# A change to a kernel

A Trainium2 kernel in raw Bass. Each change is traced through the code before it is run; then its result is given, and at the end why.

## The inputs

From the reference program:

~~~python
D_MODEL = 1024
BATCH = 1
SEQ = 1024
DEPTH = 2
DEC_BATCH = 8
DEC_SEQ = 4
PAST_LEN = 8192
PAGE_SIZE = 128
N_EVEN = (DEPTH + 1) // 2
N_ODD = DEPTH // 2
EPS = 1e-6
A_CH = 256
A_CONV = 31
B_HEAD_DIM = 64
B_HPG = 4
B_WINDOWS = (128, 512, 2048)
B_DILATIONS = (1, 4, 16)
B_GROUPS = 3
B_HEADS = B_GROUPS * B_HPG
B_SUB_WINDOW = 128
B_BLOCK = 128
N_BUCKETS = 32
MAX_DISTANCE = 2048
C_CH = 512
C_CONV = 3
D_CH = 512
D_GROUPS = 4
D_GROUP_CH = D_CH // D_GROUPS
D_CHUNK = 128
FFN_HIDDEN = -(-8 * D_MODEL // (3 * 256)) * 256
E_IN = 2 * A_CH + 3 * B_HEADS * B_HEAD_DIM
E_OUT_IN = A_CH + B_HPG * B_HEAD_DIM
O_IN = 3 * C_CH + 2 * D_CH
O_OUT_IN = C_CH + D_CH
kernel_name = "hybrid_confconv_dilattn_shortconv_gmlp_step"
~~~

The reference program's inputs, by name, type and shape:

~~~text
x_prompt: float32 [1, 1024, 1024]
x_sample: float32 [8, 4, 1024]
c_prompt: float32 [1, 1024]
c_sample: float32 [8, 1024]
state_a_conv: float32 [1, 8, 30, 256]
cache_b_kv0: float32 [1, 8, 128, 2, 4, 64]
cache_b_kv1: float32 [1, 8, 512, 2, 4, 64]
cache_b_kv2: float32 [1, 8, 2048, 2, 4, 64]
state_c_conv: float32 [1, 8, 2, 512]
rel_bias_table: float32 [32, 12]
ada_w: float32 [2, 1024, 6144]
ada_b: float32 [2, 6144]
norm_mix_g: float32 [2, 1024]
norm_ffn_g: float32 [2, 1024]
ffn_w_gate_up: float32 [2, 1024, 5632]
ffn_w_down: float32 [2, 2816, 1024]
final_norm_g: float32 [1024]
e_w_in: float32 [1, 1024, 2816]
a_conv_w: float32 [1, 31, 256]
a_conv_b: float32 [1, 256]
a_ln_g: float32 [1, 256]
a_ln_b: float32 [1, 256]
e_w_out: float32 [1, 512, 1024]
o_w_in: float32 [1, 1024, 2560]
c_conv_w: float32 [1, 3, 512]
c_conv_b: float32 [1, 512]
d_ln_g: float32 [1, 512]
d_ln_b: float32 [1, 512]
d_spatial_w: float32 [1, 4, 128, 128]
d_spatial_b: float32 [1, 4, 128]
o_w_out: float32 [1, 1024, 1024]
~~~

## The kernel

This version passes the check below. Parts that the changes do not touch are left out, as marked.

~~~python
from contextlib import ExitStack
from dataclasses import dataclass
import numpy as np
import concourse.bass as bass
from concourse import mybir
F32 = mybir.dt.float32
F32R = mybir.dt.float32r
ALU = mybir.AluOpType
ACT = mybir.ActivationFunctionType
AX_X = mybir.AxisListType.X
P = 128
D_MODEL = 1024
KT = D_MODEL // P
SEQ = 1024
NB, NS = 8, 4
S_TOK = NB * NS
TOK = SEQ + S_TOK
BLK = TOK // 3
LAST = SEQ - 2 * BLK
DILATIONS = (1, 4, 16)
WINDOWS = (128, 512, 2048)
HPG, DH = 4, 64
A_CH, A_CONV = 256, 31
C_CONV = 3
FFN = 2816
GROUPS = FFN // 256
N_BUCKETS, MAX_DISTANCE = 32, 2048
EPS = 1e-6
MASKED = -1e30
REL = 383
EXT_A = A_CONV - 1
EXT_C = C_CONV - 1
ADA_UNITS = 2 * 6 * D_MODEL // 256
V_ADA, V_MIX, V_FFN, V_FIN, V_AW, V_AB, V_ALG, V_ALB, V_CW, V_CB, V_DLG, V_DLB, V_ALL = (
    0, 96, 112, 128, 136, 198, 200, 202, 204, 216, 220, 224, 228)
def t5_bucket(dist):
    n = np.maximum(np.asarray(dist, dtype=np.int64), 0)
    exact = N_BUCKETS // 2
    large = exact + (np.log(np.maximum(n, 1) / exact) / np.log(MAX_DISTANCE / exact)
                     * (N_BUCKETS - exact)).astype(np.int32)
    return np.where(n < exact, n, np.minimum(large, N_BUCKETS - 1)).astype(np.int32)
def shape_constants():
    ident = np.eye(P, dtype=np.float32)
    rel = 255 - np.arange(REL)
    ok = (rel >= 0) & (rel <= P)
    prompt = np.zeros((N_BUCKETS + 1, 3, REL), np.float32)
    for g, d in enumerate(DILATIONS):
        prompt[t5_bucket(rel * d)[ok], g, np.nonzero(ok)[0]] = 1.0
        prompt[N_BUCKETS, g, ~ok] = MASKED
# ... lines 50 to 59 left out
    for g in (1, 2):
        dist = np.concatenate([(P - j) * DILATIONS[g], np.zeros(S_TOK, np.int64)])
        onehot[t5_bucket(dist), 3 + g, np.arange(160)] = 1.0
    mask[:, 0, :P] = np.where(j[None, :] >= row_s[:, None], 0.0, MASKED)
    mask[:, 0, P:] = np.where((col_b[None] == row_b[:, None]) & (col_s[None] <= row_s[:, None]), 0.0, MASKED)
    own = (col_b[None] == row_b[:, None]) & (col_s[None] == row_s[:, None])
    mask[:, 1:, P:] = np.where(own, 0.0, MASKED)[:, None]
    return {"ident": ident, "rel_prompt": prompt, "rel_sample": onehot, "mask_sample": mask, "row_step": steps,
            "pair_sum": np.tile(np.eye(S_TOK, 9, dtype=np.float32), (4, 1))}
@dataclass(eq=False)
class Item:
    kind: str
    raw: int = None
    unit: int = None
    big: int = None
    misc: int = None
    weights: str = ""
    col: int = 0
    role: str = ""
    layer: int = 0
    gate: int = 0
    src: str = ""
    slot: int = 0
    ready: int = 0
    first: int = None
    g: int = None
    i: int = 0
    j: int = None
    n: int = 0
    which: object = 0
    nt: int = 0
    taps: tuple = ()
    k: int = 0
    k_tiles: list = None
    vec: int = 0
    c: int = 0
# ... lines 96 to 98 left out
    x: int = 0
    v: int = 0
    new: int = 0
    qk: object = None
    tr: dict = None
    pv: object = None
    kt: int = 0
    rows: int = 0
    tp: int = 0
    tn: int = 0
    tok: int = 0
    out: int = 0
def key_tiles(g, sb):
    return 2 if (g == 0 and sb > 0) or (g == 1 and sb % 2 == 1) else 1
def make_plan():
    n = {"unit": 0, "big": 0, "misc": 0, "norm": 0}
    def take(what, count=1):
        n[what] += count
        return n[what] - count
    items = []
    ada_units, ada_open = [], []
    def ada_out():
        while ada_open:
            items.append(Item("ada_out", k=ada_open.pop().k, misc=take("misc")))
    def ada():
        ada_out()
        if len(ada_units) < ADA_UNITS:
            ada_units.append(Item("ada", k=len(ada_units), misc=take("misc")))
            ada_open.append(ada_units[-1])
            items.append(ada_units[-1])
    def dense(kind, weights, col, **kw):
        items.append(Item(kind, weights=weights, col=col, unit=take("unit"),
                          big=take("big", 2 if kind == "project" else 8), **kw))
    items.append(Item("setup", vec=take("misc"), c=take("misc"), ext=take("misc")))
# ... lines 133 to 137 left out
    def norm(layer, which):
        items.append(Item("norm", layer=layer, which=which, n=take("norm"), big=take("big")))
# ... lines 140 to 144 left out
    for g in range(3):
        for j, role in enumerate("qkv"):
            if g == 2 and role == "v":
                items.append(Item("ln_sum", which="a", nt=2))
            dense("project", "e_w_in", 2 + 3 * j + g, role=role, g=g)
            if tap < A_CONV and role != "v":
                last_tap = min(A_CONV, tap + (6 if role == "q" else 5))
                items.append(Item("conv", taps=(tap, last_tap)))
                tap = last_tap
        k_tiles = {0: [7], 1: [1, 3, 5, 7], 2: list(range(8))}[g]
        items.append(Item("tokens", g=g, v=take("misc", 8), new=take("misc"), k_tiles=k_tiles,
                          k=take("misc", len(k_tiles))))
        qk, tr, pv = {}, {}, {}
        for i in range(16 + 3):
# ... lines 159 to 171 left out
            if g == 2 and i == 12:
                items.append(Item("sample_load"))
    while len(ada_units) < ADA_UNITS:
        ada()
    ada_out()
    items.append(Item("x_back"))
    items.append(Item("sample", new=take("misc"), qk=take("big"), kt=take("misc", 8 * 5), rows=take("misc"),
                      tp=take("misc"), tn=take("misc"), pv=take("big")))
    dense("down", "e_w_out", 0, layer=0, gate=2, src="mid", slot=0, ready=1)
    items.append(Item("combine", big=take("big", 2)))
    dense("down", "e_w_out", 1, layer=0, gate=2, src="mid", slot=1, ready=2)
    items.append(Item("gate_sample", layer=0, gate=2))
    def ffn(layer):
        norm(layer, 1)
        as_made = n["norm"] - 1
        for g in range(GROUPS + 1):
            if g < GROUPS:
                dense("project", "ffn_w_gate_up", g, role="f_gate", layer=layer, j=g, **({"first": as_made} if g == 0 else {}))
                dense("project", "ffn_w_gate_up", GROUPS + g, role="f_up", layer=layer, j=g)
            if g >= 1:
                dense("down", "ffn_w_down", g - 1, layer=layer, gate=5, src="hidden", slot=(g - 1) % 2, j=g - 1)
        items.append(Item("gate_sample", layer=layer, gate=5))
    ffn(0)
# ... lines 195 to 202 left out
    for j in range(2):
        dense("project", "o_w_in", 8 + j, role="d_v", j=j)
    dense("down", "o_w_out", 0, layer=1, gate=2, src="mid", slot=0, ready=3)
    items.append(Item("ln_sum", which="d", nt=4))
    dense("down", "o_w_out", 1, layer=1, gate=2, src="mid", slot=1, ready=4)
    items.append(Item("ln_mean", which="d", nt=4, big=take("big")))
    dense("project", "o_w_in", 6, role="d_u", j=0)
    items.append(Item("d_load", misc=take("misc")))
    items.append(Item("ln_var", which="d", nt=4, big=take("big")))
    dense("project", "o_w_in", 7, role="d_u", j=1)
    items.append(Item("spatial", tok=take("misc", 9), big=take("big", 4)))
    for j in range(2):
        dense("down", "o_w_out", 2 + j, layer=1, gate=2, src="h", slot=j, ready=5 + j)
    items.append(Item("gate_sample", layer=1, gate=2))
    ffn(1)
    items.append(Item("final", n=take("norm"), big=take("big"), out=take("big", 9)))
    return items
def build_trunk(nc: bass.Bass, A: dict, O: dict):
    plan = make_plan()
    NRAW = 2
    def align(n):
        return (n + 31) // 32 * 32
    base = (nc.sbuf_base + 31) // 32 * 32
    top = [base]
    TILE4 = TOK * 4
    def region(nbytes):
        top[0] += nbytes
        return top[0] - nbytes
    R_X, R_HH, R_HL = region(KT * TILE4), region(KT * TILE4), region(KT * TILE4)
    R_MH, R_ML = region(4 * TILE4), region(4 * TILE4)
    R_W = region(6 * 8192)
    R_T = region(KT * TILE4 // 2)
    def at(name, off, shape, dt=F32):
        return nc.alloc_sbuf_tensor_at(name, shape, dt, offset=off)[:]
    small = [top[0]]
    def keep(name, shape, dt=F32):
        size = (int(np.prod(shape[1:])) * 4 + 31) // 32 * 32
        small[0] += size
        return at(name, small[0] - size, shape, dt)
    x = at("x", R_X, [P, KT, TOK])
    h_hi = at("h_hi", R_HH, [P, KT, TOK], F32R)
    h_lo = at("h_lo", R_HL, [P, KT, TOK], F32R)
    mid_hi = at("mid_hi", R_MH, [P, 2, 2, TOK], F32R)
    mid_lo = at("mid_lo", R_ML, [P, 2, 2, TOK], F32R)
    w_raw = [at(f"w_raw{s}", R_W + 8192 * s, [P, 2048]) for s in range(NRAW)]
    w_hi = [at(f"w_hi{s}", R_W + 8192 * (2 + s), [P, 2048], F32R) for s in range(2)]
    w_lo = [at(f"w_lo{s}", R_W + 8192 * (4 + s), [P, 2048], F32R) for s in range(2)]
    tmp = at("tmp", R_T, [P, 4, TOK])
    ident = keep("ident_sb", [P, P])
    mean_w = keep("mean_w", [P, P])
    pair_sum = keep("pair_sum_sb", [P, 9])
    vecs = keep("vecs", [P, V_ALL + 1])
    eps = vecs[:, V_ALL:V_ALL + 1]
    cs = keep("cs", [P, KT, S_TOK])
    small_cs = small[0] - 1024
    mod = keep("mod", [P, 12, KT, 9])
    acc_s = keep("acc_s", [P, KT, S_TOK])
    new_qk = keep("new_qk", [P, 512])
    q_new = at("q_new", small[0] - 2048, [P, 3, 2, S_TOK])
# ... lines 262 to 324 left out
    d_x = nc.dram_tensor("scratch_x", (P, KT * TOK), F32, kind="Internal").ap()
    d_rel = nc.dram_tensor("scratch_rel", (12, P * 384), F32, kind="Internal").ap()
    d_bias = nc.dram_tensor("scratch_bias_s", (P, 480), F32, kind="Internal").ap()
    d_o = nc.dram_tensor("scratch_o", (3, SEQ, 264), F32, kind="Internal").ap()
    d_kv = nc.dram_tensor("scratch_kv", (3, S_TOK, 512), F32, kind="Internal").ap()
    with ExitStack() as ctx:
        ps = ctx.enter_context(nc.psum_tensor("ps", [P, 8, 512], F32))
        def big(t):
            return ps[:, 3 * (t % 2):3 * (t % 2) + 3, :]
        def misc(q):
            return ps[:, 6 + q % 2, :]
        def sem(name):
            return ctx.enter_context(nc.semaphore(name))
        in_loaded, x_loaded, tabs_loaded = sem("in_loaded"), sem("x_loaded"), sem("tabs_loaded")
        raw_loaded = [sem(f"raw_loaded{s}") for s in range(NRAW)]
        w_hi_done, w_lo_done = sem("w_hi_done"), sem("w_lo_done")
        x_done = sem("x_done")
        big_ready, misc_ready = sem("big_ready"), sem("misc_ready")
# ... lines 343 to 372 left out
        def big_evacuated(e, t):
            e.wait_ge(big_free[t % 2], t // 2 + 1)
        def misc_evacuated(e, q):
            e.wait_ge(misc_free[q % 2], q // 2 + 1)
        def in_blocks(dst, tile, do):
            do(dst[:, 0:2 * BLK].rearrange("p (b n) -> p b n", b=2), tile[:, 0:2, 0:BLK])
            return do(dst[:, 2 * BLK:TOK], tile[:, 2, 0:BLK])
        def blocks(ap):
            return ap.rearrange("p (b n) -> p b n", b=3)
        unit_end = {}
        for it in plan:
            if it.kind in ("project", "down"):
                unit_end[it.unit] = (big_ready, it.big + (2 if it.kind == "project" else 8))
        attends = [it for it in plan if it.kind == "attend"]
        dense_items = [it for it in plan if it.kind in ("project", "down")]
        LO_DVE = (0, 2, 4, 6)
        def hi_made(e, n, k):
            e.wait_ge(nhi_act, 8 * n + k + 1)
        def lo_made(e, n, k):
            own = [j for j in range(KT) if (j in LO_DVE) == (k in LO_DVE)]
            e.wait_ge(h_dve if k in LO_DVE else h_pool, len(own) * n + own.index(k) + 1)
        squares_after = {}
        for i, it in enumerate(plan):
            if it.kind == "gate_sample":
                last = plan[i - 1]
                squares_after[last.big] = plan[i + 1].n
        def sq_tile(n, k):
            return tmp[:, 2, 0:SEQ] if k == 0 else tmp[:, 3, 0:SEQ] if k % 2 else (sq_first if n == 0 else tmp[:, 0, :])[:, 0:SEQ]
        ada_outs = [it for it in plan if it.kind == "ada_out"]
        x_tiles = [it.x for it in plan if it.kind == "x_in"]
        raw_of, raw_freed, raws = {}, [], 0
        for it in plan:
            if it.kind == "ada":
                it.raw, raws = raws, raws + 1
                raw_freed.append((misc_ready, it.misc + 1))
                continue
            u = {"rel": 0, "project": (it.unit or 0) + 1, "down": (it.unit or 0) + 1}.get(it.kind)
            if u in unit_end:
                raw_of[u], raws = raws, raws + 1
                raw_freed.append((w_lo_done, u + 1))
        ada_misc = {it.k: it.misc for it in plan if it.kind == "ada"}
        by_role = {(it.role, it.j or it.g or 0): it for it in dense_items if it.kind == "project" and it.role[0:2] != "f_"}
        K_STORES = (2, 4, 8)
        def hidden_done(it, m):
            return 2 * GROUPS * it.layer + 2 * it.j + m + 1
        def positions(g, ap):
            return ap.rearrange("p (r n) -> p r n", r=DILATIONS[g])
        def cache_cols(ap, g, a, b, s):
            v = ap.rearrange("p (h t) -> p h t", h=HPG)[:, 2 * a:2 * a + 2, :]
            return v[:, :, NS * b:NS * b + NS] if g == 0 else v[:, :, NS * b + s:NS * b + s + 1]
        CACHE_TILES = [(0, 0)] + [(1, s) for s in range(NS)] + [(2, s) for s in range(NS)]
        sample_item = next(it for it in plan if it.kind == "sample")
        state_item = next(it for it in plan if it.kind == "a_state")
        c_in_misc = {it.j: it.misc for it in plan if it.kind == "c_state_in"}
        c_conv_misc = {it.j: it.misc for it in plan if it.kind == "c_conv"}
        def o_stores(step):
            return 16 * sum(2 if n >= 32 else 1 for n in range(step % 4, step + 1, 4))
        block = ctx.enter_context(nc.Block())
        @block.sync
        def _(sp):
            def as_project(w):
                return w.rearrange("p (k n) -> p k n", k=KT)
            def as_down(w):
                return w.rearrange("p (k n) -> p k n", k=2)
            def load_raw(r, view, src):
                if r >= NRAW:
                    sp.wait_ge(*raw_freed[r - NRAW])
                sp.dma_start(view(w_raw[r % NRAW]), src).then_inc(raw_loaded[r % NRAW], 16)
            def columns(w, c):
                return w.rearrange("(k p) n -> p k n", p=P)[:, :, 256 * c:256 * c + 256]
            sp.dma_start(ident, A["ident"]).then_inc(in_loaded, 16)
            sp.dma_start(pair_sum, A["pair_sum"]).then_inc(in_loaded, 16)
            for part, names in enumerate((
                    ("ada_b",), ("norm_mix_g", "norm_ffn_g", "final_norm_g"),
                    ("a_conv_w", "a_conv_b", "a_ln_g", "a_ln_b", "c_conv_w", "c_conv_b", "d_ln_g", "d_ln_b"))):
                row = 0
                for name in names:
                    flat = A[name]
                    if len(flat.shape) == 2:
                        flat = flat.rearrange("a b -> (a b)")
                    elif len(flat.shape) == 3:
                        flat = flat.rearrange("a b c -> (a b c)")
                    k = flat.shape[0] // P
                    sp.dma_start(vrow[row:row + k, part, :], flat.rearrange("(r n) -> r n", n=P)).then_inc(in_loaded, 16)
                    row += k
            sp.dma_start(c_rows[0:1, :], A["c_prompt"]).then_inc(in_loaded, 16)
            sp.dma_start(c_rows[1:9, :], A["c_sample"]).then_inc(in_loaded, 16)
            v_last = by_role["v", 2]
            def load_cache(c):
                kv, b = divmod(c, NB)
                if c == 0:
                    sp.wait_ge(big_ready, v_last.big + 2)
                elif 3 <= c < NB + 3:
                    sp.wait_ge(misc_ready, sample_item.kt + 5 * (c - 3) + 5)
                elif c >= NB + 3:
                    sp.wait_ge(v_used, c - 3 - NB + 1)
                rows = [A[f"cache_b_kv{g}"][0, b, :, kv].rearrange("w h e -> w (h e)") for g in range(3)]
                sp.dma_start(cache[:, c % 3, 0, :], rows[0]).then_inc(cache_loaded[c % 3], 16)
                sp.dma_start(cache[:, c % 3, 1:5, :], rows[1].rearrange("(j s) e -> j s e", s=4))\
                    .then_inc(cache_loaded[c % 3], 16)
                sp.dma_start(cache[:, c % 3, 5:9, :], rows[2].rearrange("(j s) e -> j s e", s=16)[:, 0:NS, :])\
                    .then_inc(cache_loaded[c % 3], 16)
            dense_at = {it.unit: it for it in plan if it.unit is not None}
            def load_unit(u):
                it = dense_at.get(u)
                if it is None:
                    return
                w = A[it.weights][it.layer if it.weights[0:3] == "ffn" else 0]
                if it.kind == "project":
                    load_raw(raw_of[u], as_project, columns(w, it.col))
                else:
                    load_raw(raw_of[u], as_down, w[256 * it.col:256 * it.col + 256, :].rearrange("(k p) n -> p k n", p=P))
            after_v = 0
            for it in plan:
                if it.kind == "rel":
                    load_unit(0)
                elif it.kind == "ada":
                    if it.k == 1:
                        for n in range(8):
                            sp.dma_start(x_tok[:, n, :], A["x_prompt"][0, n * P:(n + 1) * P, :]).then_inc(x_loaded, 16)
                        sp.dma_start(xs_tok, A["x_sample"].rearrange("b s d -> (b s) d")).then_inc(x_loaded, 16)
                    after_v += raw_of.get(v_last.unit, raws) < it.raw
                    if after_v == 4:
                        for c in range(3):
                            load_cache(c)
                    layer, cb = divmod(it.k, 24)
                    load_raw(it.raw, as_project, columns(A["ada_w"][layer], cb))
                elif it.kind in ("project", "down"):
                    load_unit(it.unit + 1)
                elif it.kind == "sample":
                    for c in range(3, 2 * NB):
                        load_cache(c)
            fin = plan[-1]
            for n in range(9):
                big_evacuated(sp, fin.out + n)
                if n < 8:
                    sp.dma_start(O["y_prompt"][0, n * P:(n + 1) * P, :], y_rows[:, n, :]).then_inc(y_stored, 16)
                else:
                    sp.dma_start(O["y_sample"].rearrange("b s d -> (b s) d"), y_rows[0:S_TOK, n, :])\
                        .then_inc(y_stored, 16)
            sp.wait_ge(y_stored, 16 * 9)
            sp.wait_ge(st_stored, 16 * 2)
            sp.wait_ge(kv_stored, 16 * 6)
            sp.wait_ge(k_stored, 16 * K_STORES[2])
            sp.wait_ge(cst_stored, 16 * 4)
            sp.wait_ge(vd_stored, 16)
            sp.wait_ge(caches_moved, 16 * 3 * NB)
            sp.wait_ge(x_stored, 16)
            sp.wait_ge(rel_stored, 32)
            for s in range(4):
                sp.wait_ge(o_stored[s], o_stores(47 - 3 + s))
        @block.scalar
        def _(act):
            def split_hi(u):
                r = raw_of[u]
                act.wait_ge(raw_loaded[r % NRAW], 16 * (r // NRAW + 1))
                if u >= 2:
                    act.wait_ge(*unit_end[u - 2])
                act.activation(w_hi[u % 2], w_raw[r % NRAW], ACT.Copy).then_inc(w_hi_done, 1)
            def evacuate(t, func, dst, **kw):
                act.wait_ge(big_ready, t + 1)
                return act.activation(blocks(dst), big(t)[:, :, 0:BLK], func, **kw).then_inc(big_free[t % 2], 1)
            def square(n, k):
                if k >= 3:
                    act.wait_ge(sq_summed, 8 * n + k - 2)
                act.activation(sq_tile(n, k), x[:, k, 0:SEQ], ACT.Square).then_inc(sq_made, 1)
            def squares(t0):
                if t0 in squares_after:
                    for m in range(KT):
                        big_evacuated(act, t0 + m)
                        square(squares_after[t0], m)
            for it in plan:
# ... lines 545 to 549 left out
                elif it.kind == "ada":
                    if it.k == 8:
                        act.wait_ge(x_stored, 16)
                    act.wait_ge(misc_ready, it.misc + 1)
                    act.activation(ada_rows[it.k >= 8], misc(it.misc)[:, 0:256], ACT.Copy)\
                        .then_inc(misc_free[it.misc % 2], 1)
                elif it.kind == "x_in":
                    if it.k % 2:
                        act.wait_ge(big_ready, it.x + 1)
                        act.activation(x[:, it.k, 0:SEQ].rearrange("p (b n) -> p b n", b=2), big(it.x)[:, 0:2, :], ACT.Copy)
                        act.activation(x[:, it.k, SEQ:TOK], big(it.x)[:, 2, 0:S_TOK], ACT.Copy)\
                            .then_inc(big_free[it.x % 2], 1)
                    big_evacuated(act, it.x)
                    square(0, it.k)
                elif it.kind in ("norm", "final"):
# ... lines 565 to 568 left out
                    for k in range(KT if it.kind == "norm" else 0):
# ... lines 570 to 576 left out
                        else:
                            act.activation(nt[:, k, 0:SEQ], nt[:, k, 0:SEQ], ACT.Identity, bias=shift).then_inc(aff_made, 1)
                            act.wait_ge(aff_made, 4 * n + k // 2 + 1)
                            act.activation(h_hi[:, k, 0:SEQ], nt[:, k, 0:SEQ], ACT.Copy).then_inc(nhi_act, 1)
                        if k == 0:
                            act.wait_ge(affs_made, n + 1)
                            act.activation(h_hi[:, :, SEQ:TOK], nt[:, :, SEQ:TOK], ACT.Copy).then_inc(xs_hi, 1)
                    if it.kind == "final":
                        for m in range(1, 9, 2):
# ... lines 586 to 589 left out
                elif it.kind == "project":
                    if it.unit + 1 in unit_end:
                        split_hi(it.unit + 1)
                    for m in range(2):
# ... lines 594 to 600 left out
                        elif it.role == "f_up":
                            big_evacuated(act, t)
                            act.activation(mid_hi[:, it.j % 2, m, :], tmp[:, m, :], ACT.Copy).then_inc(hid_hi, 1)
                        elif it.role == "q":
                            d, g = DILATIONS[it.g], it.g
# ... lines 606 to 628 left out
                        elif it.role == "c_out":
                            big_evacuated(act, t)
                            act.activation(mid_hi[:, it.j, m, :], tmp[:, m, :], ACT.Copy).then_inc(mixed_hi, 1)
                elif it.kind == "down":
                    if it.unit + 1 in unit_end:
                        split_hi(it.unit + 1)
                    squares(it.big)
                elif it.kind == "a_state":
                    for m, (n, w) in enumerate(((EXT_A, 256), (120, 512))):
                        act.wait_ge(misc_ready, it.misc + m + 1)
                        act.activation(st_out[0:n, m:m + w // 256, :].rearrange("p a n -> p (a n)"),
                                       misc(it.misc + m)[0:n, 0:w], ACT.Copy).then_inc(misc_free[(it.misc + m) % 2], 1)
                    misc_evacuated(act, it.misc)
                    act.dma_start(O["a_conv_prompt"][0, 0], st_out[0:EXT_A, 0, :]).then_inc(st_stored, 16)
# ... lines 643 to 645 left out
                elif it.kind == "tokens":
# ... lines 647 to 649 left out
                    for n in range(len(it.k_tiles)):
                        q = it.k + n
                        act.wait_ge(misc_ready, q + 1)
                        act.activation(k_rows[:, n, :], misc(q)[:, 0:256], ACT.Copy).then_inc(misc_free[q % 2], 1)
                    for q in (it.v + 6, it.v + 7, it.new, it.k + len(it.k_tiles) - 1, it.k + max(0, len(it.k_tiles) - 2)):
                        misc_evacuated(act, q)
# ... lines 656 to 667 left out
                    W = WINDOWS[g]
# ... lines 669 to 716 left out
                elif it.kind == "ln_var":
# ... lines 718 to 722 left out
                    for m in range(it.nt):
                        act.wait_ge(ln_scaled, 2 if it.which == "a" else first + m + 1)
                        G, B = (V_ALG, V_ALB) if it.which == "a" else (V_DLG, V_DLB)
                        if it.which == "a":
                            act.activation(s if m == 0 else q, v[:, m, :], ACT.Silu, bias=vecs[:, B + m:B + m + 1],
                                           scale=vecs[:, G + m:G + m + 1]).then_inc(ln_out, 1)
                            act.wait_ge(ln_out, m + 1)
                            act.activation(mid_hi[:, 0, m, :], s if m == 0 else q, ACT.Copy).then_inc(mixed_hi, 1)
                        else:
                            act.activation(v[:, m, :], v[:, m, :], ACT.Identity, bias=vecs[:, B + m:B + m + 1],
                                           scale=vecs[:, G + m:G + m + 1]).then_inc(ln_out, 1)
                elif it.kind == "sample":
                    for n in range(1, 40, 2):
                        q = it.kt + n
                        act.wait_ge(misc_ready, q + 1)
                        w = P * (2 if n % 5 == 4 else 4)
                        act.activation(kTs[:, n % 2, 0:w], misc(q)[:, 0:w], ACT.Copy).then_inc(misc_free[q % 2], 1)
                    act.wait_ge(s_max, 1)
                    act.activation(p_s, p_s, ACT.Exp, bias=den_s[:, 0:1], accum_out=den_s[:, 1:2]).then_inc(s_exp, 1)
# ... lines 742 to 746 left out
                elif it.kind == "combine":
                    for a in range(2):
# ... lines 749 to 751 left out
                        if a == 0:
                            big_evacuated(act, sample_item.pv)
                        act.activation(mid_hi[:, 1, a, SEQ:TOK], att_s[:, a, :], ACT.Copy).then_inc(mixed_hi, 1)
                elif it.kind == "c_conv":
                    if it.j:
# ... lines 757 to 767 left out
                elif it.kind == "spatial":
                    for n in range(1, 8, 2):
                        q = it.tok + n
                        act.wait_ge(misc_ready, q + 1)
                        act.activation(vd_tok[:, n, :], misc(q), ACT.Copy).then_inc(misc_free[q % 2], 1)
                    misc_evacuated(act, it.tok + 8)
                    act.dma_start(O["d_v_sample"][0].rearrange("b s c -> (b s) c"), vd_new).then_inc(vd_stored, 16)
                    for g in range(4):
                        act.wait_ge(yd_made, g + 1)
                        act.activation(h_hi[:, g, :], ln_t[:, g % 2, :], ACT.Copy).then_inc(mixed_hi, 1)
        @block.vector
        def _(dve):
            link = [0]
            def own(ins):
                link[0] += 1
                ins.then_inc(dve_link, 1)
                dve.wait_ge(dve_link, link[0])
            ln_adds, x_dones = [0], [0]
            def add_square(n, k):
                if k >= 1:
                    dve.wait_ge(sq_made, 8 * n + k + 1)
                    if k >= 2:
                        dve.wait_ge(sq_summed, 8 * n + k - 1)
                    dve.tensor_tensor(tmp[:, 2, 0:SEQ], tmp[:, 2, 0:SEQ], sq_tile(n, k), ALU.add).then_inc(sq_summed, 1)
            def evacuate_down(t0, layer, gate):
                for m in range(KT):
                    t, g = t0 + m, mod[:, 6 * layer + gate, m, 0:1]
                    dve.wait_ge(big_ready, t + 1)
                    for dst, src in ((x[:, m, 0:2 * BLK].rearrange("p (b n) -> p b n", b=2), big(t)[:, 0:2, 0:BLK]),
                                     (x[:, m, 2 * BLK:SEQ], big(t)[:, 2, 0:LAST])):
                        dve.scalar_tensor_tensor(dst, src, g, dst, ALU.mult, ALU.add)
                    dve.tensor_tensor(acc_s[:, m, :], big(t)[:, 2, LAST:BLK], acc_s[:, m, :], ALU.add)\
                        .then_inc(big_free[t % 2], 1)
                    if t0 in squares_after and m >= 1:
                        add_square(squares_after[t0], m - 1)
            def low(dst, hi, src):
                return dve.tensor_tensor(dst, src, hi.bitcast(F32), ALU.subtract)
            for it in plan:
# ... lines 806 to 853 left out
                elif it.kind in ("norm", "final"):
# ... lines 855 to 874 left out
                    def scaled(k):
                        dve.scalar_tensor_tensor(nt[:, k, 0:SEQ], x[:, k, 0:SEQ], mod[:, c, k, 0:1], rs[:, 0:SEQ],
                                                 ALU.mult, ALU.mult).then_inc(xn_made, 1)
# ... lines 878 to 894 left out
                    for k in range(KT + 1):
                        if k + 2 < KT:
                            scaled(k + 2)
                        if k - 1 in LO_DVE:
                            hi_made(dve, n, k - 1)
                            dve.scalar_tensor_tensor(h_lo[:, k - 1, 0:SEQ], nt[:, k - 1, 0:SEQ], mod[:, c - 1, k - 1, 0:1],
                                                     h_hi[:, k - 1, 0:SEQ].bitcast(F32), ALU.add, ALU.subtract).then_inc(h_dve, 1)
                elif it.kind == "project":
                    for m in range(2):
# ... lines 904 to 907 left out
                        T = big(t)
# ... lines 909 to 957 left out
                elif it.kind in ("conv", "c_conv"):
# ... lines 959 to 973 left out
                    for k in taps:
                        for m in range(2):
                            w = vecs[:, w0 + width * k + col + m:w0 + width * k + col + m + 1]
                            for sample in range(2):
# ... lines 978 to 983 left out
                                else:
                                    dve.wait_ge(done, before - 4 + 2 * m + sample + 1)
                                    ins = dve.scalar_tensor_tensor(dst, src, w, dst, ALU.mult, ALU.add)
                                ins.then_inc(done, 1)
# ... lines 988 to 1078 left out
                elif it.kind == "sample":
# ... lines 1080 to 1103 left out
                    own(dve.reciprocal(den_s[:, 2:3], den_s[:, 1:2]))
                    dve.tensor_scalar(p_s, p_s, den_s[:, 2:3], None, ALU.mult).then_inc(s_norm, 1)
                    dve.wait_ge(misc_ready, it.tn + 1)
                    dve.tensor_copy(pT_n.rearrange("p g r -> p (g r)"), misc(it.tn)[0:S_TOK, 0:384])\
                        .then_inc(misc_free[it.tn % 2], 1)
                    rows = nat.rearrange("p g n a c -> p g (n a) c")
                    C = comb
# ... lines 1111 to 1126 left out
                    O_ = [rows[:, g, :, 0:128].rearrange("p n (h d) -> p n h d", h=2) for g in range(3)]
# ... lines 1128 to 1167 left out
                    def mixed(g):
                        t, y = it.big + g, ln_t[:, g % 2, :]
                        dve.wait_ge(big_ready, t + 1)
                        dve.tensor_tensor(y[:, 0:SEQ].rearrange("p (n i) -> p n i", i=P),
                                          big(t)[:, 0:2, :].rearrange("p b (n i) -> p (b n) i", i=P),
                                          bs_b[:, g, :].unsqueeze(1).to_broadcast([P, 8, P]), ALU.add)
                        dve.tensor_tensor(y[:, SEQ:TOK].rearrange("p (b s) -> p b s", b=NB),
                                          big(t)[:, 2, 0:S_TOK].rearrange("p (b s) -> p b s", b=NB),
                                          bs_b[:, g, 0:NS].unsqueeze(1).to_broadcast([P, NB, NS]), ALU.add)\
                            .then_inc(big_free[t % 2], 1)
                        big_evacuated(dve, t)
                        dve.tensor_tensor(y, y, u_fm[:, g, :], ALU.mult).then_inc(yd_made, 1)
                    def mixed_lo(g):
                        dve.wait_ge(mixed_hi, 8 + g + 1)
                        dve.wait_ge(yd_made, g + 1)
                        ins = low(h_lo[:, g, :], h_hi[:, g, :], ln_t[:, g % 2, :])
                        if g % 2:
                            ins.then_inc(mixed_ready, 1)
                        else:
                            own(ins)
# ... lines 1188 to 1197 left out
                        mixed_lo(g - 1)
                    mixed_lo(3)
        @block.gpsimd
        def _(pool):
            link = [0]
            def own(ins):
                link[0] += 1
                ins.then_inc(pool_link, 1)
                pool.wait_ge(pool_link, link[0])
            splits = [0]
            def split_lo(u):
                pool.wait_ge(w_hi_done, u + 1)
                pool.tensor_tensor(w_lo[u % 2], w_raw[raw_of[u] % NRAW], w_hi[u % 2].bitcast(F32), ALU.subtract)\
                    .then_inc(w_lo_done, 1)
                splits[0] = u + 1
            def splits_done():
                pool.wait_ge(w_lo_done, splits[0])
            def move_caches(b):
                for g in range(3):
                    W = WINDOWS[g]
                    src = A[f"cache_b_kv{g}"][0, b, NS:W].rearrange("w k h e -> (w k h e)")
                    dst = O[f"kv{g}_sample"][0, b, 0:W - NS].rearrange("w k h e -> (w k h e)")
                    pool.dma_start(dst.rearrange("(n c) -> n c", c=2048), src.rearrange("(n c) -> n c", c=2048))\
                        .then_inc(caches_moved, 16)
            moved = [0]
            for it in plan:
                if it.kind == "setup":
                    pool.dma_start(tab, A["rel_bias_table"]).then_inc(tabs_loaded, 16)
# ... lines 1226 to 1316 left out
        def _(pe):
            def big_slot(t):
                if t >= 2:
                    pe.wait_ge(big_free[t % 2], t // 2)
            def misc_slot(q):
                if q >= 2:
                    pe.wait_ge(misc_free[q % 2], q // 2)
            def dense_tile(t, K, w, x_hi, x_lo):
                big_slot(t)
                for k in range(K):
                    for n, (wt, xt) in enumerate(((w(w_hi_s, k), x_hi), (w(w_hi_s, k), x_lo), (w(w_lo_s, k), x_hi))):
                        for b in range(3):
                            mm = pe.matmul(big(t)[:, b, 0:BLK], wt, xt[:, k, b * BLK:b * BLK + BLK],
                                           start=(k == 0 and n == 0), stop=(k == K - 1 and n == 2))
                mm.then_inc(big_ready, 1)
            w_hi_s, w_lo_s = 0, 1
            def project(u, t):
                pe.wait_ge(w_lo_done, u + 1)
                halves = [w[u % 2].rearrange("p (k n) -> p k n", k=KT) for w in (w_hi, w_lo)]
                for m in range(2):
                    dense_tile(t + m, KT, lambda s, k: halves[s][:, k, m * P:m * P + P], h_hi, h_lo)
            def project_as_made(u, t, n):
                pe.wait_ge(w_lo_done, u + 1)
                halves = [w[u % 2].rearrange("p (k n) -> p k n", k=KT) for w in (w_hi, w_lo)]
                for m in range(2):
                    big_slot(t + m)
                for k in range(KT):
                    hi_made(pe, n, k)
                    if k == 0:
                        pe.wait_ge(xs_hi, n + 1)
                    for step, (s, xt) in enumerate(((0, h_hi), (1, h_hi), (0, h_lo))):
                        if step == 2:
                            lo_made(pe, n, k)
                            if k == 0:
                                pe.wait_ge(xs_lo, n + 1)
                        for m in range(2):
                            for b in range(3):
                                mm = pe.matmul(big(t + m)[:, b, 0:BLK], halves[s][:, k, m * P:m * P + P],
                                               xt[:, k, b * BLK:b * BLK + BLK],
                                               start=(k == 0 and step == 0), stop=(k == KT - 1 and step == 2))
                            if k == KT - 1 and step == 2:
                                mm.then_inc(big_ready, 1)
            def down(u, t, x_hi, x_lo):
                pe.wait_ge(w_lo_done, u + 1)
                halves = [w[u % 2].rearrange("p (k n) -> p k n", k=2) for w in (w_hi, w_lo)]
                for m in range(KT):
                    dense_tile(t + m, 2, lambda s, k: halves[s][:, k, m * P:m * P + P], x_hi, x_lo)
            def mean(t, src):
                big_slot(t)
                for b in range(3):
                    mm = pe.matmul(big(t)[:, b, 0:BLK], mean_w, src[:, b * BLK:b * BLK + BLK], start=True, stop=True)
                mm.then_inc(big_ready, 1)
            for it in plan:
                if it.kind == "setup":
                    pe.wait_ge(in_loaded, 16 * 16)
                    pe.wait_ge(consts_made, 1)
                    col = 0
                    for part, n in enumerate((V_MIX, V_AW - V_MIX, V_ALL - V_AW)):
                        mm = pe.transpose(misc(it.vec)[:, col:col + n], vrow[0:n, part, :], ident[0:n, 0:n])
                        col += n
# ... lines 1377 to 1403 left out
                            .then_inc(misc_ready, 1)
                    for n in range(2):
                        q = it.rels + n
                        misc_slot(q)
                        for s in range(3):
                            mm = pe.matmul(misc(q)[:, 160 * s:160 * s + 160],
                                           tab_s[:, max(0, 3 * n + s - 3)].rearrange("k h t -> k (h t)"),
                                           oh_s[:, 3 * n + s, :], start=True, stop=True)
                        mm.then_inc(misc_ready, 1)
                elif it.kind == "ada":
                    if it.k == 0:
                        misc_evacuated(pe, next(i.c for i in plan if i.kind == "setup"))
                    pe.wait_ge(raw_loaded[it.raw % NRAW], 16 * (it.raw // NRAW + 1))
                    misc_slot(it.misc)
                    w = w_raw[it.raw % NRAW].rearrange("p (k n) -> p k n", k=KT)
                    for k in range(KT):
                        j = S_TOK * (k % 4)
                        mm = pe.matmul(misc(it.misc)[j:j + S_TOK, 0:256], cs[:, k, :], w[:, k, :],
                                       start=(k < 4), stop=(k >= 4), skip_group_check=True)
                    mm.then_inc(misc_ready, 1)
                elif it.kind == "ada_out":
                    misc_evacuated(pe, ada_misc[it.k])
                    misc_slot(it.misc)
                    for m in range(2):
                        mm = pe.matmul(misc(it.misc)[:, 9 * m:9 * m + 9], ada_rows[it.k >= 8][:, m * P:m * P + P], pair_sum,
                                       start=True, stop=True)
                    mm.then_inc(misc_ready, 1)
# ... lines 1431 to 1443 left out
                elif it.kind == "project":
                    if it.first is None:
                        project(it.unit, it.big)
                    else:
                        project_as_made(it.unit, it.big, it.first)
                elif it.kind == "down":
                    if it.src == "hidden":
# ... lines 1451 to 1453 left out
                    if it.src in ("mid", "hidden"):
                        down(it.unit, it.big, mid_hi[:, it.slot], mid_lo[:, it.slot])
                    else:
                        down(it.unit, it.big, h_hi[:, 2 * it.slot:2 * it.slot + 2, :], h_lo[:, 2 * it.slot:2 * it.slot + 2, :])
                elif it.kind == "a_state":
                    for s in range(2):
# ... lines 1460 to 1652 left out
_OUTS = [("y_prompt", (1, 1024, 1024)), ("y_sample", (8, 4, 1024)), ("a_conv_prompt", (1, 1, 30, 256)),
# ... lines 1654 to 1657 left out
def kernel(**inputs):
# ... lines 1659 to 1662 left out
    for name, a in {**inputs, **shape_constants()}.items():
        a = np.ascontiguousarray(a)
        arrays[f"in_{name}"] = a
        A[name] = nc.dram_tensor(f"in_{name}", a.shape, mybir.dt.from_np(a.dtype), kind="ExternalInput").ap()
    for name, shape in _OUTS:
        O[name] = nc.dram_tensor(f"out_{name}", shape, F32, kind="ExternalOutput").ap()
# ... lines 1669 to 1672 left out
~~~

## The check

Each version is built for the chip and then run in the instruction-level simulator with its race detector on. The run must end, and the outputs must be finite and agree with the reference within bounds. A version can fail by a data race, a semaphore race, a deadlock, NaN or inf, wrong values, a read of memory that it has not written, or a refusal by the build. The simulator fills memory that was never written with NaN and refuses most reads of bytes that still belong to an earlier tile. The race detector takes semaphore waits and drains, with what follows from them, as order. Queue order serves between TensorE's matmuls and transposes, except in the row-tile case below; on another engine it does not order a compute instruction's write after an earlier compute instruction's read, whatever the distance. It also counts as data races, when nothing orders them, two engines on one PSUM bank and 32-partition quadrant, reads included; two matmuls from different row tiles of one tiling mode into one bank and quadrant; and two Pool instructions in which different Q7 cores both read or both write the same 16 partitions, the cores being counted from each operand's start partition. A wait on an engine's compute instruction covers its earlier compute instructions. Most reads of SBUF or PSUM bytes last written under another tensor's name are refused, padding included.

## Change 1, to the kernel above

~~~diff
--- before.py
+++ after.py
@@ -69,7 +69,7 @@
 @dataclass(eq=False)
 class Item:
     kind: str
-    raw: int = None
+    raw: object = None
     unit: int = None
     big: int = None
     misc: int = None
@@ -108,6 +108,14 @@
     tn: int = 0
     tok: int = 0
     out: int = 0
+@dataclass(eq=False)
+class Raw:
+    order: int
+    slot: int
+    turn: int
+    before: tuple
+    freed: tuple
+    free_at: int
 def key_tiles(g, sb):
     return 2 if (g == 0 and sb > 0) or (g == 1 and sb % 2 == 1) else 1
 def make_plan():
@@ -219,7 +227,7 @@
     return items
 def build_trunk(nc: bass.Bass, A: dict, O: dict):
     plan = make_plan()
-    NRAW = 2
+    NRAW = 3
     def align(n):
         return (n + 31) // 32 * 32
     base = (nc.sbuf_base + 31) // 32 * 32
@@ -230,7 +238,7 @@
         return top[0] - nbytes
     R_X, R_HH, R_HL = region(KT * TILE4), region(KT * TILE4), region(KT * TILE4)
     R_MH, R_ML = region(4 * TILE4), region(4 * TILE4)
-    R_W = region(6 * 8192)
+    R_W = region((NRAW + 2) * 8192)
     R_T = region(KT * TILE4 // 2)
     def at(name, off, shape, dt=F32):
         return nc.alloc_sbuf_tensor_at(name, shape, dt, offset=off)[:]
@@ -245,8 +253,8 @@
     mid_hi = at("mid_hi", R_MH, [P, 2, 2, TOK], F32R)
     mid_lo = at("mid_lo", R_ML, [P, 2, 2, TOK], F32R)
     w_raw = [at(f"w_raw{s}", R_W + 8192 * s, [P, 2048]) for s in range(NRAW)]
-    w_hi = [at(f"w_hi{s}", R_W + 8192 * (2 + s), [P, 2048], F32R) for s in range(2)]
-    w_lo = [at(f"w_lo{s}", R_W + 8192 * (4 + s), [P, 2048], F32R) for s in range(2)]
+    w_lo = [at(f"w_lo{s}", R_W + 8192 * s, [P, 2048], F32R) for s in range(NRAW)]
+    w_hi = [at(f"w_hi{s}", R_W + 8192 * (NRAW + s), [P, 2048], F32R) for s in range(2)]
     tmp = at("tmp", R_T, [P, 4, TOK])
     ident = keep("ident_sb", [P, P])
     mean_w = keep("mean_w", [P, P])
@@ -400,16 +408,21 @@
             return tmp[:, 2, 0:SEQ] if k == 0 else tmp[:, 3, 0:SEQ] if k % 2 else (sq_first if n == 0 else tmp[:, 0, :])[:, 0:SEQ]
         ada_outs = [it for it in plan if it.kind == "ada_out"]
         x_tiles = [it.x for it in plan if it.kind == "x_in"]
-        raw_of, raw_freed, raws = {}, [], 0
-        for it in plan:
+        use_at = {it.unit: i for i, it in enumerate(plan) if it.unit is not None}
+        raw_of, raw_last, raw_turns = {}, [None] * NRAW, []
+        def take_raw(freed, free_at):
+            slot = min(range(NRAW), key=lambda s: raw_last[s].free_at if raw_last[s] else -1)
+            old = raw_last[slot]
+            raw_turns.append(slot)
+            raw_last[slot] = Raw(len(raw_turns), slot, raw_turns.count(slot), old.freed if old else None, freed, free_at)
+            return raw_last[slot]
+        for i, it in enumerate(plan):
             if it.kind == "ada":
-                it.raw, raws = raws, raws + 1
-                raw_freed.append((misc_ready, it.misc + 1))
+                it.raw = take_raw((misc_ready, it.misc + 1), i)
                 continue
             u = {"rel": 0, "project": (it.unit or 0) + 1, "down": (it.unit or 0) + 1}.get(it.kind)
             if u in unit_end:
-                raw_of[u], raws = raws, raws + 1
-                raw_freed.append((w_lo_done, u + 1))
+                raw_of[u] = take_raw(unit_end[u], use_at[u])
         ada_misc = {it.k: it.misc for it in plan if it.kind == "ada"}
         by_role = {(it.role, it.j or it.g or 0): it for it in dense_items if it.kind == "project" and it.role[0:2] != "f_"}
         K_STORES = (2, 4, 8)
@@ -435,9 +448,9 @@
             def as_down(w):
                 return w.rearrange("p (k n) -> p k n", k=2)
             def load_raw(r, view, src):
-                if r >= NRAW:
-                    sp.wait_ge(*raw_freed[r - NRAW])
-                sp.dma_start(view(w_raw[r % NRAW]), src).then_inc(raw_loaded[r % NRAW], 16)
+                if r.before:
+                    sp.wait_ge(*r.before)
+                sp.dma_start(view(w_raw[r.slot]), src).then_inc(raw_loaded[r.slot], 16)
             def columns(w, c):
                 return w.rearrange("(k p) n -> p k n", p=P)[:, :, 256 * c:256 * c + 256]
             sp.dma_start(ident, A["ident"]).then_inc(in_loaded, 16)
@@ -491,7 +504,7 @@
                         for n in range(8):
                             sp.dma_start(x_tok[:, n, :], A["x_prompt"][0, n * P:(n + 1) * P, :]).then_inc(x_loaded, 16)
                         sp.dma_start(xs_tok, A["x_sample"].rearrange("b s d -> (b s) d")).then_inc(x_loaded, 16)
-                    after_v += raw_of.get(v_last.unit, raws) < it.raw
+                    after_v += raw_of[v_last.unit].order < it.raw.order
                     if after_v == 4:
                         for c in range(3):
                             load_cache(c)
@@ -525,10 +538,10 @@
         def _(act):
             def split_hi(u):
                 r = raw_of[u]
-                act.wait_ge(raw_loaded[r % NRAW], 16 * (r // NRAW + 1))
+                act.wait_ge(raw_loaded[r.slot], 16 * r.turn)
                 if u >= 2:
                     act.wait_ge(*unit_end[u - 2])
-                act.activation(w_hi[u % 2], w_raw[r % NRAW], ACT.Copy).then_inc(w_hi_done, 1)
+                act.activation(w_hi[u % 2], w_raw[r.slot], ACT.Copy).then_inc(w_hi_done, 1)
             def evacuate(t, func, dst, **kw):
                 act.wait_ge(big_ready, t + 1)
                 return act.activation(blocks(dst), big(t)[:, :, 0:BLK], func, **kw).then_inc(big_free[t % 2], 1)
@@ -1207,7 +1220,7 @@
             splits = [0]
             def split_lo(u):
                 pool.wait_ge(w_hi_done, u + 1)
-                pool.tensor_tensor(w_lo[u % 2], w_raw[raw_of[u] % NRAW], w_hi[u % 2].bitcast(F32), ALU.subtract)\
+                pool.tensor_tensor(w_lo[raw_of[u].slot], w_raw[raw_of[u].slot], w_hi[u % 2].bitcast(F32), ALU.subtract)\
                     .then_inc(w_lo_done, 1)
                 splits[0] = u + 1
             def splits_done():
@@ -1332,12 +1345,12 @@
             w_hi_s, w_lo_s = 0, 1
             def project(u, t):
                 pe.wait_ge(w_lo_done, u + 1)
-                halves = [w[u % 2].rearrange("p (k n) -> p k n", k=KT) for w in (w_hi, w_lo)]
+                halves = [w.rearrange("p (k n) -> p k n", k=KT) for w in (w_hi[u % 2], w_lo[raw_of[u].slot])]
                 for m in range(2):
                     dense_tile(t + m, KT, lambda s, k: halves[s][:, k, m * P:m * P + P], h_hi, h_lo)
             def project_as_made(u, t, n):
                 pe.wait_ge(w_lo_done, u + 1)
-                halves = [w[u % 2].rearrange("p (k n) -> p k n", k=KT) for w in (w_hi, w_lo)]
+                halves = [w.rearrange("p (k n) -> p k n", k=KT) for w in (w_hi[u % 2], w_lo[raw_of[u].slot])]
                 for m in range(2):
                     big_slot(t + m)
                 for k in range(KT):
@@ -1358,7 +1371,7 @@
                                 mm.then_inc(big_ready, 1)
             def down(u, t, x_hi, x_lo):
                 pe.wait_ge(w_lo_done, u + 1)
-                halves = [w[u % 2].rearrange("p (k n) -> p k n", k=2) for w in (w_hi, w_lo)]
+                halves = [w.rearrange("p (k n) -> p k n", k=2) for w in (w_hi[u % 2], w_lo[raw_of[u].slot])]
                 for m in range(KT):
                     dense_tile(t + m, 2, lambda s, k: halves[s][:, k, m * P:m * P + P], x_hi, x_lo)
             def mean(t, src):
@@ -1413,9 +1426,9 @@
                 elif it.kind == "ada":
                     if it.k == 0:
                         misc_evacuated(pe, next(i.c for i in plan if i.kind == "setup"))
-                    pe.wait_ge(raw_loaded[it.raw % NRAW], 16 * (it.raw // NRAW + 1))
+                    pe.wait_ge(raw_loaded[it.raw.slot], 16 * it.raw.turn)
                     misc_slot(it.misc)
-                    w = w_raw[it.raw % NRAW].rearrange("p (k n) -> p k n", k=KT)
+                    w = w_raw[it.raw.slot].rearrange("p (k n) -> p k n", k=KT)
                     for k in range(KT):
                         j = S_TOK * (k % 4)
                         mm = pe.matmul(misc(it.misc)[j:j + S_TOK, 0:256], cs[:, k, :], w[:, k, :],
~~~

### Trace

1. Hunks in order.
 - `Item.raw` becomes an object; a new `Raw` record has order, slot, turn, before, freed and free_at.
 - `NRAW` goes 2 to 3, so `raw_loaded` has three semaphores. `R_W` shrinks from 6 to 5 blocks of 8192 bytes.
 - `w_lo{s}` now lies at `R_W + 8192*s`, the bytes of `w_raw{s}`; `w_hi` moves to blocks 3 and 4.
 - `take_raw` chooses a slot by smallest `free_at`; a unit frees its slot at `unit_end[u]`, an ada at `(misc_ready, it.misc + 1)`.
 - `load_raw` waits on `r.before`. `after_v` compares orders.
 - `split_hi`, `split_lo`, `project`, `project_as_made`, `down` and the PE ada branch index by slot and turn.

2. Layout. Raw and low blocks 0, 1, 2 cover bytes 0 to 24575 of the region; high blocks cover 24576 to 40959. The region has 5 * 8192 = 40960 bytes, so `w_hi1` ends exactly at its end, where `R_T` begins. The total drops by 8192 bytes, and `raw_loaded` takes one extra semaphore. Offsets stay multiples of 32 relative to the base. The only new overlap in printed lines is `w_raw{s}` with `w_lo{s}`.

3. Allocation by hand. The first three calls find `raw_last[s]` None, key -1, and take slots 0, 1, 2 with `before` None, so no wait. The count is taken after the append, so the first use has turn 1 and waits for 16. The second use of a slot has turn 2 and waits for 32. `old` is read before replacement, so `before` is the former occupant's tuple. Does the `before` of a slot cover all earlier occupants? Each occupant's own use waited for its load, and that load waited for the one before, so the chain closes it.

4. Does SP issue loads in the order of allocation? The allocator visits rel for unit 0, ada for itself, project and down for `it.unit + 1`. SP walks the same plan: `load_unit(0)` at rel, `load_raw(it.raw, ...)` at ada, `load_unit(it.unit + 1)` at a dense item. For the last unit, `dense_at.get(u)` is None and `u in unit_end` is false, so both skip. The orders agree, and with them the turns.

5. Can a load wait for something in the future? Take the load of unit u+1 at item i = `use_at[u]`. Unit u's slot has free_at i; the other two hold work freed at smaller indices, for steady dense work u-1 and u-2. The minimum is u-2, so the wait is `unit_end[u-2]`. Between units, with u+1 loaded and unused, an ada sees one slot with a future free_at and two with past ones, and takes the older. Early on, the first adas come before `rel` and rotate over all three slots; unit 0 then takes the one freed earliest. At the last unit no next load exists. Every wait names an earlier plan item.

6. Does ACT close a cycle? At item u it runs `split_hi(u + 1)` before the tiles of u. It needs the load of u+1, which needs a freed tuple from before item u, and it also waits `unit_end[u-1]` for `w_hi`. PE completes u-1 with evacuations that belong to earlier items or to tiles already passed. A load waiting for an ada needs only that earlier PE ada item. Pool then needs `w_hi_done`, and PE needs `w_lo_done`. No edge points forward. Pool's calls of `split_lo` are left out, but their waits and count are unchanged.

7. The cache loads in SP. Formerly `raw_of.get(v_last.unit, raws) < it.raw` compared zero-based numbers; now both are one-based orders, so the truth is equal for each ada. `raw_of[v_last.unit]` exists, because the dense item before loaded it. Thus `load_cache(0)` still sits at the fourth ada after that load and waits for `v_last.big + 2`, which depends only on loads already issued. The 14 loads at sample keep their waits.

8. The in-place split. Pool runs `pool.tensor_tensor(w_lo[slot], w_raw[slot], w_hi[u % 2].bitcast(F32), ALU.subtract)`. Output and first input have the same start, dtype width, shape and order, so each element is read before its own address is written. Both are SBUF and Pool may use them. Is ACT still reading `w_raw` then? `pool.wait_ge(w_hi_done, u + 1)` follows the completed Copy of that unit. The DMA landed before it, by ACT's wait of `16 * r.turn`. For unit 5, say, Pool waits for 6.

9. Names. A project load fills 8 * 256 = 2048 columns, a down load 2 * 1024 = 2048. ACT and Pool read `w_raw` after that full write. Pool rewrites all 2048 under `w_lo`, and PE reads them under `w_lo` after `w_lo_done` u+1. If an ada next takes the slot, its DMA rewrites all 2048 under `w_raw`, and PE reads `w_raw`. Nobody reads `w_raw` between the split and the reload: no printed line does.

10. Overwriting a low block. The next DMA into the slot waits `unit_end[u]`, big_ready >= big + 2 or big + 8. The increment is on the last matmul of the last tile; the Trainium skill's TensorE page says matmuls complete in program order, so all reads of `w_lo` are done. PE's `w_lo_done` wait also brings in Pool's write and, through `w_hi_done`, ACT's read. The old release by `w_lo_done` would have been too early for aliased bytes, but it is gone from both unit paths. For an ada, `misc_ready` stands on its eighth matmul.

11. Is the high block safe? `w_hi[u % 2]` is rewritten for u+2 only after `unit_end[u]`; that covers PE directly and Pool's read through `w_lo_done`. Unchanged.

12. Semaphore counting. Could two DMAs share `raw_loaded[s]` in flight? The DMA skill page warns against that. Turn t+1 is issued after the release of turn t, whose consumer waited for 16t. So the count is exactly 16t at issue.

13. Operands at PE. `halves[0]` is the high and `halves[1]` the low half in all three functions, as `w_hi_s, w_lo_s = 0, 1` and the step tuples expect. Both are F32R with k=8 or k=2 views. `w.rearrange` rebinding inside the comprehension is local. The ada branch uses the same F32 view as before.

14. Lines 262 to 324 are left out; whether another scratch tensor lies inside `R_W` at an offset of the old layout is not printed. Pool's list and setup are partly left out too. No printed line shows such a use.

15. Weighing. The riskiest new access is the SP DMA that rewrites a block which PE reads as `w_lo`; `raw_of[u] = take_raw(unit_end[u], use_at[u])` with `sp.wait_ge(*r.before)` closes it. The in-place subtract is closed by the `w_hi_done` wait. No fault stands on the printed lines, so the forecast is a pass, with hidden aliases in `R_W` as the residual risk.

Verdict before the run: it passes the check (chance of passing: 86 in 100).

### Result

The version passed the check. It also gave the right result on a Trainium2 chip.

## Why change 1 passed

A near version deadlocked:

~~~text
DeadlockException: Deadlock detected!
simulate(): machine quiescent with 27 timeline(s) still parked — deadlock:
  core 0 I-192: parked on SemWait { wait: SyncWait { sync_type: semaphore, id: 109, ant_name: Some("big_ready"), wait_mode: sem_ge_imm, wait_value: Some(21), wait_reg: None }, receive_overhead_ns: 0 }
  core 0 I-2300: parked on SemWait { wait: SyncWait { sync_type: semaphore, id: 110, ant_name: Some("misc_ready"), wait_mode: sem_ge_imm, wait_value: Some(54), wait_reg: None }, receive_overhead_ns: 7 }
[cut]
~~~

From that version to this one (the hunks that bear on the fault; 8 others are left out):

~~~diff
--- before.py
+++ after.py
@@ -401,14 +409,19 @@
         ada_outs = [it for it in plan if it.kind == "ada_out"]
         x_tiles = [it.x for it in plan if it.kind == "x_in"]
-        raw_of, raw_freed, raws = {}, [], 0
-        for it in plan:
+        use_at = {it.unit: i for i, it in enumerate(plan) if it.unit is not None}
+        raw_of, raw_last, raw_turns = {}, [None] * NRAW, []
+        def take_raw(freed, free_at):
+            slot = min(range(NRAW), key=lambda s: raw_last[s].free_at if raw_last[s] else -1)
+            old = raw_last[slot]
+            raw_turns.append(slot)
+            raw_last[slot] = Raw(len(raw_turns), slot, raw_turns.count(slot), old.freed if old else None, freed, free_at)
+            return raw_last[slot]
+        for i, it in enumerate(plan):
             if it.kind == "ada":
-                it.raw, raws = raws, raws + 1
-                raw_freed.append((misc_ready, it.misc + 1))
+                it.raw = take_raw((misc_ready, it.misc + 1), i)
                 continue
             u = {"rel": 0, "project": (it.unit or 0) + 1, "down": (it.unit or 0) + 1}.get(it.kind)
             if u in unit_end:
-                raw_of[u], raws = raws, raws + 1
-                raw_freed.append(unit_end[u])
+                raw_of[u] = take_raw(unit_end[u], use_at[u])
         ada_misc = {it.k: it.misc for it in plan if it.kind == "ada"}
         by_role = {(it.role, it.j or it.g or 0): it for it in dense_items if it.kind == "project" and it.role[0:2] != "f_"}
@@ -436,7 +449,7 @@
                 return w.rearrange("p (k n) -> p k n", k=2)
             def load_raw(r, view, src):
-                if r >= NRAW:
-                    sp.wait_ge(*raw_freed[r - NRAW])
-                sp.dma_start(view(w_raw[r % NRAW]), src).then_inc(raw_loaded[r % NRAW], 16)
+                if r.before:
+                    sp.wait_ge(*r.before)
+                sp.dma_start(view(w_raw[r.slot]), src).then_inc(raw_loaded[r.slot], 16)
             def columns(w, c):
                 return w.rearrange("(k p) n -> p k n", p=P)[:, :, 256 * c:256 * c + 256]
~~~

The easiest thing to break was the longer hold on a slot. `w_lo{s}` now shares the bytes of `w_raw{s}`, so a unit's slot is free only at `unit_end[u]`, not at its split. A unit is loaded well before its use: unit 0 at `rel`, unit u+1 at the item of unit u, with `ada` loads in between.

The near version had that late release too, but took slots in rotation: `sp.wait_ge(*raw_freed[r - NRAW])`. The third load after a unit's load then waits for that unit's end. If the loads in between are `ada` loads, SP stops before the third, PE waits for that load's data ahead of the unit, and the unit never ends. The message fits: one wait on `big_ready` for 21, likely SP's for a unit's end, and one on `misc_ready` for 54, likely VectorE's for a tile of attention scores that PE makes after an `ada`. It names neither engines nor a unit.

Here `slot = min(range(NRAW), key=lambda s: raw_last[s].free_at if raw_last[s] else -1)` leaves the slot of a loaded, unused unit alone and takes the one freed earliest in plan order. With three slots and one such unit at most, every `r.before` names an earlier item. The release by `unit_end[u]` also protects PE's reads of `w_lo`. The rule comes from the code; the circular wait is confirmed by the message.

The trace in hindsight. Step 5 decided it: a pending unit's slot has a future `free_at`, so an `ada` takes one of the other two, and "Every wait names an earlier plan item". Step 6 carried that to ACT and PE, and step 10 closed the overwrite of `w_lo`.

Step 7 is false in "The 14 loads at sample": `range(3, 2 * NB)` with NB = 8 gives 3 to 15, which is 13 calls.

Step 14 rested on left-out lines, as did step 6 for Pool's `split_lo` calls and step 9 for other readers of `w_raw`. The passing check settles these for this version, and the chip run gave the right result as well.

To carry over. When a buffer's release moves from an early step to the end of its use, recheck the slot choice: for each load, see that the release it waits for belongs to work that comes before the load's own consumer in the plan, above all where prefetched units sit across other loads.
